# A change to a kernel

A Trainium2 kernel in Tile. Each change is traced through the code before it is run; then its result is given, and at the end why.

## The inputs

From the reference program:

~~~python
D_MODEL = 1024
BATCH = 1
SEQ = 256
DEPTH = 1
MOBA_HEADS = 8
MOBA_HEAD_DIM = 64
MOBA_WIDTH = MOBA_HEADS * MOBA_HEAD_DIM
MOBA_ROT_DIM = MOBA_HEAD_DIM // 4
MOBA_BLOCK = 256
MOBA_TOPK = 3
MOBA_Q_CHUNK = 128
MLA_HEADS = 8
MLA_NOPE = 64
MLA_ROPE = 32
MLA_V = 64
MLA_Q_LORA = 384
MLA_KV_LORA = 256
MLA_WIDTH = MLA_HEADS * MLA_V
MLA_Q_BLOCK = 128
ROPE_THETA = 500000.0
D_FF = 4 * D_MODEL
EPS = 1e-6
IN_WIDTH = 3 * MOBA_WIDTH + MLA_Q_LORA + MLA_KV_LORA + MLA_ROPE + 2 * D_MODEL
DEPTH_2 = 2
N_MIXERS = 2
HG_HEADS = 8
HG_DK = D_MODEL // HG_HEADS
HG_DV = D_MODEL // HG_HEADS
HG_KDIM = HG_HEADS * HG_DK
HG_VDIM = HG_HEADS * HG_DV
HG_CHUNK = 64
N_HGRN = (DEPTH_2 + 1) // 2
LRU_WIDTH = D_MODEL
LRU_BLOCKS = 4
LRU_BW = LRU_WIDTH // LRU_BLOCKS
CONV_WIDTH = 4
LRU_C = 8.0
N_LRU = DEPTH_2 // 2
D_FF_2 = ((8 * D_MODEL // 3 + 255) // 256) * 256
_drawn_inputs = setup_inputs
def setup_inputs(seed=0):
    out = dict(first_inputs(seed))
    for name, value in second_inputs(seed + 1).items():
        if name != "x":
            out[name + "_2"] = value
    return out
def setup_inputs(seed=0):
    import zlib
    import numpy as np
    out = dict(_drawn_inputs(seed))
    spreads = {}
    factors = {'b_gate': 8.0,
     'norm_mix_2': 3.044,
     'norm_ffn_2': 4.676,
     'norm_final_2': 8.176,
     'hgrn_lb_2': 8.0,
     'hgrn_norm_2': 7.107,
     'lru_conv_b_2': 14.922,
     'lru_ba_2': 64.0,
     'lru_bx_2': 64.0}
    for name, (base, spread) in spreads.items():
        noise = np.random.default_rng([zlib.crc32(name.encode()), seed]).standard_normal(out[name].shape)
        drawn = base * np.exp(spread * noise) if base else spread * noise
        out[name] = __import__('jax').numpy.asarray(drawn.astype(out[name].dtype))
    for name, factor in factors.items():
        out[name] = (out[name] * factor).astype(out[name].dtype)
    return out
~~~

## The kernel

This version passes the check below. Parts that the changes do not touch are left out, as marked.

~~~python
import math
from contextlib import ExitStack
import concourse.bass as bass
import concourse.tile as tile
from concourse import mybir
from concourse._compat import with_exitstack
import concourse._compat as _compat
def _warn_once_fixed(msg, *args, **kwargs):
    kwargs.pop("level", None)
    pass
_compat.warn_once_per_call_stack = _warn_once_fixed
_compat.log.warn_once_per_call_stack = _warn_once_fixed
try:
    import concourse.bass as _b
    _b.log.warn_once_per_call_stack = _warn_once_fixed
except Exception:
    pass
F32 = mybir.dt.float32
F32R = mybir.dt.float32r
BF16 = mybir.dt.bfloat16
I32 = mybir.dt.int32
U8 = mybir.dt.uint8
AF = mybir.ActivationFunctionType
ALU = mybir.AluOpType
AX = mybir.AxisListType
P = 128
D = 1024
S = 256
NF = 22
EPS = 1e-6
NEG = -1.0e30
LEVELS = (1, 2, 4, 8, 16, 32, 64)
C_ID, C_CAUSAL, C_LEVEL = 0, 128, 256
C_FREQ = C_LEVEL + 64 * len(LEVELS)
C_SIGN = C_FREQ + 48
C_END = C_SIGN + 48
# ... lines 37 to 39 left out
def tile_two_blocks(ctx: ExitStack, tc: tile.TileContext, io: dict, out: bass.AP):
    nc = tc.nc
    te, act, dve, pool, sp = nc.tensor, nc.scalar, nc.vector, nc.gpsimd, nc.sync
    cst = ctx.enter_context(tc.tile_pool(name="cst", bufs=1))
    wst = ctx.enter_context(tc.tile_pool(name="wst", bufs=3))
    whp = ctx.enter_context(tc.tile_pool(name="whp", bufs=4))
    wlp = ctx.enter_context(tc.tile_pool(name="wlp", bufs=4))
    big = ctx.enter_context(tc.tile_pool(name="big", bufs=23))
    mid = ctx.enter_context(tc.tile_pool(name="mid", bufs=5))
    rows = ctx.enter_context(tc.tile_pool(name="rows", bufs=2))
    sml = ctx.enter_context(tc.tile_pool(name="sml", bufs=8))
    psum = ctx.enter_context(tc.tile_pool(name="psum", bufs=1, space=bass.MemoryType.PSUM))
    serial = [0]
    def _n(p):
        serial[0] += 1
        return f"{p}{serial[0]}"
    def slot(shape, dt=F32):
        return big.tile(shape, dt, name=_n("b"), tag="b")
    def half(shape, dt=F32):
        return mid.tile(shape, dt, name=_n("m"), tag="m")
    def small(shape, dt=F32):
        return sml.tile(shape, dt, name=_n("s"), tag="s")
    def bank(shape, tag, bufs):
        return psum.tile(shape, F32, name=_n("p"), tag=tag, bufs=bufs)
    def pmm(shape):
        return bank(shape, "mm", 4)
    def paux(shape):
        return bank(shape, "aux", 2)
    def ptp(shape):
        return bank(shape, "tp", 2)
    con = cst.tile([P, C_END], F32, name="con")
    vec = cst.tile([P, V_END], F32, name="vec")
    pos_i = cst.tile([P, 2], I32, name="pos_i")
    ident = con[:, C_ID:C_ID + P]
    def row(name, n=D, off=0):
        r = rows.tile([P, n], F32, name=_n("r"), tag="r")
        a = io[name]
        sp.dma_start(r, bass.AP(tensor=a.tensor, offset=a.offset + off, ap=[[0, P], [1, n]]))
        return r
    x = []
    for t in range(2):
        xt = slot([P, D])
        sp.dma_start(xt, io["x"][t])
        x.append(xt)
    sp.dma_start(con, io["con"])
    g_mix = row("g_pre_mix")
    sp.dma_start(pos_i, io["pos"])
    sp.dma_start(vec, io["vec"])
    neg_half = cst.tile([P, 8], F32, name="neg_half")
    dve.memset(neg_half, -0.5)
    half_pi = cst.tile([P, 1], F32, name="half_pi")
    dve.memset(half_pi, math.pi / 2)
    ident_b = cst.tile([P, P], BF16, name="ident_b")
    dve.tensor_copy(ident_b, ident)
    causal_b = cst.tile([P, P], BF16, name="causal_b")
    dve.tensor_copy(causal_b, con[:, C_CAUSAL:C_CAUSAL + P])
    lmask = cst.tile([P, 64 * len(LEVELS)], U8, name="lmask")
    dve.tensor_copy(lmask, con[:, C_LEVEL:C_LEVEL + 64 * len(LEVELS)])
    dmask = cst.tile([P, P], U8, name="dmask")
    dve.tensor_copy(dmask, ident)
    def weights(name, i):
        a = io[name]
        n = a.shape[2]
        st = wst.tile([P, n], F32, name=_n("w"), tag="w")
        sp.dma_start(st, a[i])
        hi = whp.tile([P, n], F32R, name=_n("wh"), tag="wh")
        lo = wlp.tile([P, n], F32R, name=_n("wl"), tag="wl")
        h = n // 2
        for p in range(2):
            s = slice(p * h, (p + 1) * h)
            act.activation(hi[:, s], st[:, s], AF.Copy)
            dve.tensor_tensor(lo[:, s], st[:, s], hi[:, s].bitcast(F32), op=ALU.subtract)
        return hi, lo
    class Split:
        def __init__(self, nk, per=4):
            self.per = per
            self.parts = [(slot([P, min(per, nk - k), S], F32R), slot([P, min(per, nk - k), S], F32R))
                          for k in range(0, nk, per)]
        def h(self, k, c=slice(0, S)):
            return self.parts[k // self.per][0][:, k % self.per, c]
        def l(self, k, c=slice(0, S)):
            return self.parts[k // self.per][1][:, k % self.per, c]
        def write(self, k0, n, src, c=slice(0, S)):
            hi, lo = self.parts[k0 // self.per]
            k = k0 % self.per
            h = hi[:, k:k + n, c]
            act.activation(h, src, AF.Copy)
            dve.tensor_tensor(lo[:, k:k + n, c], src, h.bitcast(F32), op=ALU.subtract)
    def three(o, sh, sl, mh, ml, start, stop):
        te.matmul(o, sh, mh, start=start, stop=False)
        te.matmul(o, sh, ml, start=False, stop=False)
        te.matmul(o, sl, mh, start=False, stop=stop)
    def tok(t):
        return slice(t * P, (t + 1) * P)
    def gemm_tok(X, name, c0, nk, n, kpc):
        ps = [pmm([P, n]) for _ in range(2)]
        for c in range(nk // kpc):
            hi, lo = weights(name, c0 + c)
            hv = hi.rearrange("p (k n) -> p k n", n=n)
            lv = lo.rearrange("p (k n) -> p k n", n=n)
            for t in range(2):
                for kk in range(kpc):
                    k = c * kpc + kk
                    three(ps[t], X.h(k, tok(t)), X.l(k, tok(t)), hv[:, kk], lv[:, kk], k == 0, k == nk - 1)
        return ps
    def gemm_feat(X, name, c, nk=8, ps=None):
        hi, lo = weights(name, c)
        ps = ps if ps is not None else pmm([P, 2, S])
        hv = hi.rearrange("p (m k n) -> p m k n", m=2, k=nk)
        lv = lo.rearrange("p (m k n) -> p m k n", m=2, k=nk)
        for m in range(2):
            for k in range(nk):
                te.matmul(ps[:, m], hv[:, m, k], X.h(k), start=k == 0, stop=False)
                te.matmul(ps[:, m], hv[:, m, k], X.l(k), start=False, stop=False)
                te.matmul(ps[:, m], lv[:, m, k], X.h(k), start=False, stop=k == nk - 1)
        return ps
    class Outer:
        def __init__(self, name, nk):
            self.name, self.nk, self.k = name, nk, 0
            self.ps = None
        def add(self, c, ops):
            if self.ps is None:
                self.ps = [[pmm([P, 512]) for _ in range(2)] for _ in range(2)]
            hi, lo = weights(self.name, c)
            hv = hi.rearrange("p (k n) -> p k n", k=2)
            lv = lo.rearrange("p (k n) -> p k n", k=2)
            for t in range(2):
                for kk in range(2):
                    k = 2 * c + kk
                    xh, xl = ops[kk]
                    f, e = k == 0, k == self.nk - 1
                    o = self.ps[t]
                    ns = [slice(0, 512), slice(512, 1024)]
                    for n in range(2):
                        te.matmul(o[n], xh[:, tok(t)], hv[:, kk, ns[n]], start=f, stop=False)
                    for n in range(2):
                        te.matmul(o[n], xh[:, tok(t)], lv[:, kk, ns[n]], start=False, stop=False)
                    for n in range(2):
                        te.matmul(o[n], xl[:, tok(t)], hv[:, kk, ns[n]], start=False, stop=e)
    def rstd_of(ms, n):
        r = small([P, n])
        pool.tensor_scalar(r, ms, EPS, None, op0=ALU.add)
        pool.tensor_tensor(r, r, neg_half[:, :n], op=ALU.pow)
        return r
    def rstd_row(src, width):
        srcs = src if isinstance(src, list) else [src]
        ms = small([P, len(srcs)])
        for i, s in enumerate(srcs):
            junk = half(list(s.shape)) if s.shape[-1] <= 512 else slot(list(s.shape))
            act.activation(junk, s, AF.Square, scale=1.0 / math.sqrt(width), accum_out=ms[:, i:i + 1])
        if len(srcs) == 1:
            return rstd_of(ms, 1)
        m2 = small([P, 1])
        pool.tensor_tensor(m2, ms[:, 0:1], ms[:, 1:2], op=ALU.add)
        return rstd_of(m2, 1)
    def transpose_in(X, src, nk, t, k0=0):
        for g in range(0, nk, 4):
            n = min(4, nk - g)
            pt = ptp([P, n, P])
            for i in range(n):
                te.transpose(pt[:, i], src[:, (g + i) * P:(g + i + 1) * P], ident)
            X.write(k0 + g, n, pt, tok(t))
    def norm_feat(x, g):
        X = Split(8)
        for t in range(2):
            r = rstd_row(x[t], D)
            xn = slot([P, D])
            dve.scalar_tensor_tensor(xn, x[t], r, g, op0=ALU.mult, op1=ALU.mult)
            transpose_in(X, xn, 8, t)
        return X
    def add_normed(x, ps, g):
        xo = []
        for t in range(2):
            r = rstd_row(ps[t], D)
            o = slot([P, D])
            for n in range(2):
                s = slice(n * 512, (n + 1) * 512)
                dve.scalar_tensor_tensor(o[:, s], ps[t][n], r, g[:, s], op0=ALU.mult, op1=ALU.mult)
                pool.tensor_tensor(o[:, s], o[:, s], x[t][:, s], op=ALU.add)
            xo.append(o)
        return xo
    def add_plain(x, ps):
        xo = []
        for t in range(2):
            o = slot([P, D])
            for n in range(2):
                s = slice(n * 512, (n + 1) * 512)
                dve.tensor_tensor(o[:, s], ps[t][n], x[t][:, s], op=ALU.add)
            xo.append(o)
        return xo
    h = norm_feat(x, g_mix)
    pos_f = cst.tile([P, 2], F32, name="pos_f")
# ... lines 232 to 235 left out
    MAGIC = 1.5 * 2 ** 23
    ang = cst.tile([P, 2, 48], F32, name="ang")
    k1 = cst.tile([P, 2, 48], F32, name="k1")
    k2 = cst.tile([P, 2, 48], F32, name="k2")
# ... lines 240 to 252 left out
    sin_t = cst.tile([P, 2, 48], F32, name="sin_t")
    cos_t = cst.tile([P, 2, 48], F32, name="cos_t")
# ... lines 255 to 258 left out
    lbs = cst.tile([P, 8], F32, name="lbs")
    oml = cst.tile([P, 8], F32, name="oml")
    sp8 = cst.tile([P, 3, 8], F32, name="sp8")
    def small_tables():
# ... lines 263 to 288 left out
        for i, f in enumerate((-8.0, -16.0, 8.0)):
            dve.tensor_scalar(sp8[:, i], q, f, None, op0=ALU.mult)
    def rope(dst, src, nh, r, t):
        o = 0 if r == 16 else 16
        hf = r // 2
        c = cos_t[:, t, o:o + r][:, None].to_broadcast([P, nh, r])
        s0 = sin_t[:, t, o:o + hf][:, None].to_broadcast([P, nh, hf])
        s1 = sin_t[:, t, o + hf:o + r][:, None].to_broadcast([P, nh, hf])
        a, b = half([P, nh, r]), half([P, nh, r])
        pool.tensor_tensor(a, src, c, op=ALU.mult)
        pool.tensor_tensor(b[:, :, :hf], src[:, :, hf:], s0, op=ALU.mult)
        pool.tensor_tensor(b[:, :, hf:], src[:, :, :hf], s1, op=ALU.mult)
        if dst.shape[1] != nh:
            n = dst.shape[1]
            pool.tensor_tensor(dst, a.to_broadcast([P, n, r]), b.to_broadcast([P, n, r]), op=ALU.add)
        else:
            pool.tensor_tensor(dst, a, b, op=ALU.add)
    gq = row("g_q_norm", 384)
    gkv = row("g_kv_norm", 256)
    ps_q = gemm_tok(h, "w_cq", 0, 8, 384, 4)
    ps_kv = gemm_tok(h, "w_ckv", 0, 8, 288, 4)
    kr = []
    cqT, ckvT = Split(3), Split(2)
    kcat = [[slot([P, D])[:, :768].rearrange("p (h d) -> p h d", d=96) for _ in range(2)] for _ in range(1)][0]
    for t in range(2):
        r = rstd_row(ps_q[t], 384)
        cn = half([P, 384])
        dve.scalar_tensor_tensor(cn, ps_q[t], r, gq, op0=ALU.mult, op1=ALU.mult)
# ... lines 317 to 324 left out
    def qkv(i, ropes):
        ps = gemm_tok(h, "w_qkv", 2 * i, 8, 512, 4)
        o = slot([P, 2, 512])
        for t in range(2):
            act.activation(o[:, t], ps[t], AF.Copy)
            if ropes:
                v = o[:, t].rearrange("p (h d) -> p h d", d=64)[:, :, :16]
                rope(v, v, 8, 16, t)
        return o
    def moba_t(o):
        T = slot([P, 4, S])
        for t in range(2):
            pt = ptp([P, 4, P])
            for j in range(4):
                te.transpose(pt[:, j], o[:, t, j * P:(j + 1) * P], ident)
            dve.tensor_copy(T[:, :, tok(t)], pt)
        return T
    q_a = qkv(0, True)
    k_a = qkv(1, True)
    QT = moba_t(q_a)
    KT = moba_t(k_a)
# ... lines 346 to 348 left out
        ps = gemm_tok(cqT, "w_uq", n, 3, 384, 3)
        for t in range(2):
            act.activation(qb[t][:, 4 * n:4 * n + 4], ps[t].rearrange("p (h d) -> p h d", d=96), AF.Copy)
    for t in range(2):
        rope(qb[t][:, :, 64:96], qb[t][:, :, 64:96], 8, 32, t)
    v_b = slot([P, 2, 512])
    ukh, ukl = weights("w_ukv", 0)
    for n in range(2):
        for t in range(2):
            ps = pmm([P, 512])
            for k in range(2):
                c = slice((2 * n + k) * 512, (2 * n + k + 1) * 512)
                three(ps, ckvT.h(k, tok(t)), ckvT.l(k, tok(t)), ukh[:, c], ukl[:, c], k == 0, k == 1)
            kv = ps.rearrange("p (h d) -> p h d", d=128)
            act.activation(kcat[t][:, 4 * n:4 * n + 4, :64], kv[:, :, :64], AF.Copy)
            dve.tensor_copy(v_b[:, t, n * 256:(n + 1) * 256].rearrange("p (h d) -> p h d", d=64), kv[:, :, 64:])
    def mla_t(o):
        T = [slot([P, 4, S]) for _ in range(2)]
        for g in range(2):
            for t in range(2):
                pt = ptp([P, 4, P])
                for j in range(4):
                    te.transpose(pt[:96, j], o[t][:, 4 * g + j], ident)
                dve.tensor_copy(T[g][:96, :, tok(t)], pt[:96])
        return T
    QBT = mla_t(qb)
    KBT = mla_t(kcat)
    def attention(qk, v, scale):
        O = Split(4)
# ... lines 378 to 414 left out
    def qk_moba(hd):
        e = hd % 2
        return QT[e * 64:(e + 1) * 64, hd // 2], KT[e * 64:(e + 1) * 64, hd // 2]
    def qk_mla(hd):
        return QBT[hd // 4][:96, hd % 4], KBT[hd // 4][:96, hd % 4]
    OA = attention(qk_moba, v_a, 64 ** -0.5)
    small_tables()
    OB = attention(qk_mla, v_b, 96 ** -0.5)
    gates = [slot([P, 2, 2, S]) for _ in range(4)]
    for j in range(8):
        ps = gemm_feat(h, "w_gate", j)
        for ab in range(2):
# ... lines 427 to 430 left out
    g_post = row("g_post_mix")
    g_mlp = row("g_pre_mlp")
    M = Split(8)
    mix_out = Outer("w_out", 8)
    for c in range(4):
        hi, lo = weights("w_branch", c)
        hv = hi.rearrange("p (m a k n) -> p m a k n", m=2, a=2, k=4)
        lv = lo.rearrange("p (m a k n) -> p m a k n", m=2, a=2, k=4)
        mg = half([P, 2, S])
        for m in range(2):
            ps = paux([P, 2, S])
            for ab, O in enumerate((OA, OB)):
                for k in range(4):
                    te.matmul(ps[:, ab], hv[:, m, ab, k], O.h(k), start=k == 0, stop=False)
                    te.matmul(ps[:, ab], hv[:, m, ab, k], O.l(k), start=False, stop=False)
                    te.matmul(ps[:, ab], lv[:, m, ab, k], O.h(k), start=False, stop=k == 3)
            pr = half([P, 2, S])
            dve.tensor_tensor(pr, ps, gates[c][:, m], op=ALU.mult)
            dve.tensor_tensor(mg[:, m], pr[:, 0], pr[:, 1], op=ALU.add)
        M.write(2 * c, 2, mg)
    for c in range(4):
        mix_out.add(c, [(M.h(2 * c + i), M.l(2 * c + i)) for i in range(2)])
    x = add_normed(x, mix_out.ps, g_post)
    h = norm_feat(x, g_mlp)
    g_pmlp = row("g_post_mlp")
    down = Outer("w_down", 32)
    pend = []
    for j in range(16):
        ps = gemm_feat(h, "w_up", j, ps=paux([P, 2, S]))
        r = half([P, 2, S])
        act.activation(r, ps, AF.Relu)
        m = Split(2)
        pool.tensor_tensor(r, r, r, op=ALU.mult)
        m.write(0, 2, r)
        pend.append((j, m))
        if len(pend) > 1:
            i, m = pend.pop(0)
            down.add(i, [(m.h(0), m.l(0)), (m.h(1), m.l(1))])
    for i, m in pend:
        down.add(i, [(m.h(0), m.l(0)), (m.h(1), m.l(1))])
    x = add_normed(x, down.ps, g_pmlp)
    def swiglu(x, l):
        h = norm_feat(x, row("norm_ffn", off=l * D))
        o = Outer("w_fout%d" % l, NF)
        pend = []
        parts = []
        for j in range(NF):
            ps = gemm_feat(h, "w_fin%d" % l, j, ps=paux([P, 2, S]))
            g = half([P, S])
            act.activation(g, ps[:, 0], AF.Silu)
            if j % 2 == 0:
                m = Split(2)
            dve.tensor_tensor(g, ps[:, 1], g, op=ALU.mult)
            m.write(j % 2, 1, g[:, None])
            parts.append((m.h(j % 2), m.l(j % 2)))
            if j >= 2 and j % 2 == 0:
                o.add(j // 2 - 1, parts[j - 2:j])
        o.add(NF // 2 - 1, parts[NF - 2:])
        return add_plain(x, o.ps)
    h = norm_feat(x, row("norm_mix"))
    fT, qT, kT = ([slot([P, 4, S]) for _ in range(2)] for _ in range(3))
    for c in range(4):
        ps = gemm_feat(h, "w_hgf", c)
        sg, sn = half([P, 2, S]), half([P, 2, S])
        act.activation(sg, ps, AF.Sigmoid)
        act.activation(sn, ps, AF.Sigmoid, scale=-1.0)
# ... lines 497 to 501 left out
    for c in range(4):
        ps = gemm_feat(h, "w_hgq", c)
        act.activation(qT[c // 2][:, 2 * (c % 2):2 * (c % 2) + 2], ps, AF.Silu)
    v = [slot([P, D]) for _ in range(2)]
    for n in range(2):
        ps = gemm_tok(h, "w_hgv", 2 * n, 8, 512, 4)
        for t in range(2):
            act.activation(v[t][:, n * 512:(n + 1) * 512], ps[t], AF.Copy)
    gT = [slot([P, 4, S]) for _ in range(2)]
    G = Split(8)
    Ad, Ax = [], []
    for g in range(2):
        q, k, f = qT[g], kT[g], fT[g]
        A = slot([P, 4, 2, P])
# ... lines 516 to 527 left out
    T = list(fT)
# ... lines 529 to 551 left out
    O = [[None, None], [None, None]]
    for g in range(2):
        ps = paux([P, 4, P])
        for i in range(4):
            te.matmul(ps[:, i], kT[g][:, i, tok(0)], qT[g][:, i, tok(1)], start=True, stop=True)
        A = half([P, 4, P])
# ... lines 558 to 576 left out
        ps = gemm_feat(h, "w_hgg", c)
        act.activation(gT[c // 2][:, 2 * (c % 2):2 * (c % 2) + 2], ps, AF.Silu)
    mix_out = Outer("w_hgo", 8)
    for t in range(2):
        for g in range(2):
# ... lines 582 to 585 left out
            dve.scalar_tensor_tensor(og, pt, vec[:, V_HNORM:V_HNORM + 1], gT[g][:, :, tok(t)],
                                     op0=ALU.mult, op1=ALU.mult)
            G.write(4 * g, 4, og, tok(t))
    for c in range(4):
        mix_out.add(c, [(G.h(2 * c + i), G.l(2 * c + i)) for i in range(2)])
    x = add_plain(x, mix_out.ps)
    x = swiglu(x, 0)
    h = norm_feat(x, row("norm_mix", off=D))
    UC = Split(8)
    uc = [slot([P, 4, S]) for _ in range(2)]
    for c in range(4):
        ps = gemm_feat(h, "w_lu", c)
        for m in range(2):
# ... lines 599 to 602 left out
            for d in (1, 2, 3):
                dve.scalar_tensor_tensor(u[:, d:], ps[:, m, :S - d], cw(3 - d), u[:, d:],
                                         op0=ALU.mult, op1=ALU.add)
        UC.write(2 * c, 2, uc[c // 2][:, 2 * (c % 2):2 * (c % 2) + 2])
    rr, ig = ([slot([P, 4, S]) for _ in range(2)] for _ in range(2))
    for c in range(2):
        hi, lo = weights("w_ax", c)
        hv = hi.rearrange("p (b a m k n) -> p b a m k n", b=2, a=2, m=2, k=2)
        lv = lo.rearrange("p (b a m k n) -> p b a m k n", b=2, a=2, m=2, k=2)
        for b in range(2):
            for a, (dst, vb) in enumerate(((rr, V_BA), (ig, V_BX))):
                ps = pmm([P, 2, S])
                for m in range(2):
                    for k in range(2):
                        kk = 4 * c + 2 * b + k
                        te.matmul(ps[:, m], hv[:, b, a, m, k], UC.h(kk), start=k == 0, stop=False)
                        te.matmul(ps[:, m], hv[:, b, a, m, k], UC.l(kk), start=False, stop=False)
                        te.matmul(ps[:, m], lv[:, b, a, m, k], UC.h(kk), start=False, stop=k == 1)
# ... lines 621 to 638 left out
    mix_out = Outer("w_lo", 8)
    G = Split(8)
    for c in range(4):
        ps = gemm_feat(h, "w_ly", c)
# ... lines 643 to 646 left out
    for c in range(4):
        mix_out.add(c, [(G.h(2 * c + i), G.l(2 * c + i)) for i in range(2)])
    x = add_plain(x, mix_out.ps)
    x = swiglu(x, 1)
    g = row("norm_final")
    for t in range(2):
        r = rstd_row(x[t], D)
        o = slot([P, D])
        dve.scalar_tensor_tensor(o, x[t], r, g, op0=ALU.mult, op1=ALU.mult)
        sp.dma_start(out[0, tok(t)], o)
def _constants(np):
    c = np.zeros((P, C_END), np.float32)
    i = np.arange(P)
    c[:, C_ID:C_ID + P] = np.eye(P)
    c[:, C_CAUSAL:C_CAUSAL + P] = np.where(i[None, :] > i[:, None], NEG, 0.0)
    for n, s in enumerate(LEVELS):
        j = np.arange(64)
        m = ((i[:, None] // (2 * s)) == (j[None, :] // s)) & ((i[:, None] // s) % 2 == 0)
        c[:, C_LEVEL + 64 * n:C_LEVEL + 64 * (n + 1)] = m
    o = C_FREQ
    for r in (16, 32):
        f = np.float32(500000.0) ** (-np.arange(r // 2, dtype=np.float32) * np.float32(2.0 / r))
        c[:, o:o + r] = np.concatenate([f, f])
        c[:, C_SIGN + o - C_FREQ:C_SIGN + o - C_FREQ + r] = np.repeat([-1.0, 1.0], r // 2)
        o += r
    return c
def _layout(np, i):
    def tok(w, kpc, n):
        K, N = w.shape
        a = w.reshape(K // (128 * kpc), kpc, 128, N // n, n).transpose(3, 0, 2, 1, 4)
        return a.reshape(-1, 128, kpc * n)
    def feat(w):
        K, M = w.shape
        return w.reshape(K // 128, 128, M // 256, 2, 128).transpose(2, 1, 3, 0, 4).reshape(M // 256, 128, -1)
    def pair(w):
        K, M = w.shape
        return w.reshape(K // 128, 128, 2, M // 256, 128).transpose(3, 1, 2, 0, 4).reshape(M // 256, 128, -1)
    def col(v):
        return v.reshape(-1, 128).T
# ... lines 686 to 694 left out
    a["w_cq"] = tok(w[:, 1536:1920], 4, 384)
    a["w_ckv"] = tok(w[:, 1920:2208], 4, 288)
    a["w_qkv"] = tok(w[:, :1536], 4, 512)
    a["w_gate"] = pair(w[:, 2208:])
    a["w_uq"] = tok(i["w_uq"][0], 3, 384)
    a["w_ukv"] = i["w_ukv"][0].reshape(2, 128, 2, 512).transpose(1, 2, 0, 3).reshape(1, 128, 2048)
    br = np.stack([i["w_branch_a"][0], i["w_branch_b"][0]]).reshape(2, 4, 128, 4, 2, 128)
    a["w_branch"] = br.transpose(3, 2, 4, 0, 1, 5).reshape(4, 128, 2048)
    a["w_out"] = tok(i["w_out"][0], 2, D)
    a["w_up"] = feat(i["w_up"][0])
    a["w_down"] = tok(i["w_down"][0], 2, D)
    hw = i["hgrn_w_in_2"][0]
    a["w_hgq"] = feat(hw[:, :1024])
    a["w_hgf"] = feat(hw[:, 1024:2048])
    a["w_hgv"] = tok(hw[:, 2048:3072], 4, 512)
    a["w_hgg"] = feat(hw[:, 3072:])
    a["w_hgo"] = tok(i["hgrn_w_out_2"][0], 2, D)
    lw = i["lru_w_in_2"][0]
    a["w_ly"] = feat(lw[:, :1024])
    a["w_lu"] = feat(lw[:, 1024:])
    ax = np.stack([i["lru_wa_2"][0], i["lru_wx_2"][0]]).reshape(2, 2, 2, 2, 128, 2, 128)
    a["w_ax"] = ax.transpose(1, 4, 2, 0, 5, 3, 6).reshape(2, 128, 2048)
    a["w_lo"] = tok(i["lru_w_out_2"][0], 2, D)
    for l in range(2):
        a["w_fin%d" % l] = pair(i["ffn_w_in_2"][l])
        a["w_fout%d" % l] = tok(i["ffn_w_out_2"][l], 2, D)
# ... lines 721 to 725 left out
def kernel(**inputs):
# ... lines 727 to 732 left out
    arrays, io = {}, {}
    for name, a in _layout(_np, {k: _np.asarray(v) for k, v in inputs.items()}).items():
        a = _np.ascontiguousarray(a)
        arrays[f"in_{name}_dram"] = a
        io[name] = nc.dram_tensor(f"in_{name}_dram", a.shape, _mybir.dt.from_np(a.dtype), kind="ExternalInput").ap()
    out = nc.dram_tensor("out_0_dram", (1, S, D), _mybir.dt.float32, kind="ExternalOutput").ap()
# ... lines 739 to 743 left out
~~~

## The check

Each version is built for the chip and then run in the instruction-level simulator with its race detector on. The run must end, and the outputs must be finite and agree with the reference within bounds. A version can fail by a data race, a semaphore race, a deadlock, NaN or inf, wrong values, a read of memory that it has not written, or a refusal by the build. The simulator fills memory that was never written with NaN and refuses most reads of bytes that still belong to an earlier tile. Tile gives a tile its slot at its first write; tiles of one tag take their slots in the order in which the code first writes them, while other ready work may be reordered; a deadlock over slots is found when the kernel is built.

## Change 1, to the kernel above

~~~diff
--- before.py
+++ after.py
@@ -29,6 +29,9 @@
 NF = 22
 EPS = 1e-6
 NEG = -1.0e30
+N_ST, N_W, N_BIG, N_MID = 4, 8, 22, 7
+HOLD = 3
+AHEAD = 3
 LEVELS = (1, 2, 4, 8, 16, 32, 64)
 C_ID, C_CAUSAL, C_LEVEL = 0, 128, 256
 C_FREQ = C_LEVEL + 64 * len(LEVELS)
@@ -41,11 +44,11 @@
     nc = tc.nc
     te, act, dve, pool, sp = nc.tensor, nc.scalar, nc.vector, nc.gpsimd, nc.sync
     cst = ctx.enter_context(tc.tile_pool(name="cst", bufs=1))
-    wst = ctx.enter_context(tc.tile_pool(name="wst", bufs=3))
-    whp = ctx.enter_context(tc.tile_pool(name="whp", bufs=4))
-    wlp = ctx.enter_context(tc.tile_pool(name="wlp", bufs=4))
-    big = ctx.enter_context(tc.tile_pool(name="big", bufs=23))
-    mid = ctx.enter_context(tc.tile_pool(name="mid", bufs=5))
+    wst = ctx.enter_context(tc.tile_pool(name="wst", bufs=N_ST))
+    whp = ctx.enter_context(tc.tile_pool(name="whp", bufs=N_W))
+    wlp = ctx.enter_context(tc.tile_pool(name="wlp", bufs=N_W))
+    big = ctx.enter_context(tc.tile_pool(name="big", bufs=N_BIG))
+    mid = ctx.enter_context(tc.tile_pool(name="mid", bufs=N_MID))
     rows = ctx.enter_context(tc.tile_pool(name="rows", bufs=2))
     sml = ctx.enter_context(tc.tile_pool(name="sml", bufs=8))
     psum = ctx.enter_context(tc.tile_pool(name="psum", bufs=1, space=bass.MemoryType.PSUM))
@@ -76,11 +79,14 @@
         a = io[name]
         sp.dma_start(r, bass.AP(tensor=a.tensor, offset=a.offset + off, ap=[[0, P], [1, n]]))
         return r
-    x = []
-    for t in range(2):
-        xt = slot([P, D])
-        sp.dma_start(xt, io["x"][t])
-        x.append(xt)
+    def load_x():
+        x = []
+        for t in range(2):
+            xt = slot([P, D])
+            sp.dma_start(xt, io["x"][t])
+            x.append(xt)
+        return x
+    x = load_x()
     sp.dma_start(con, io["con"])
     g_mix = row("g_pre_mix")
     sp.dma_start(pos_i, io["pos"])
@@ -104,16 +110,14 @@
         sp.dma_start(st, a[i])
         hi = whp.tile([P, n], F32R, name=_n("wh"), tag="wh")
         lo = wlp.tile([P, n], F32R, name=_n("wl"), tag="wl")
-        h = n // 2
-        for p in range(2):
-            s = slice(p * h, (p + 1) * h)
-            act.activation(hi[:, s], st[:, s], AF.Copy)
-            dve.tensor_tensor(lo[:, s], st[:, s], hi[:, s].bitcast(F32), op=ALU.subtract)
+        act.activation(hi, st, AF.Copy)
+        dve.tensor_tensor(lo, st, hi.bitcast(F32), op=ALU.subtract)
         return hi, lo
     class Split:
         def __init__(self, nk, per=4):
             self.per = per
-            self.parts = [(slot([P, min(per, nk - k), S], F32R), slot([P, min(per, nk - k), S], F32R))
+            new = slot if min(per, nk) > 2 else half
+            self.parts = [(new([P, min(per, nk - k), S], F32R), new([P, min(per, nk - k), S], F32R))
                           for k in range(0, nk, per)]
         def h(self, k, c=slice(0, S)):
             return self.parts[k // self.per][0][:, k % self.per, c]
@@ -131,51 +135,63 @@
         te.matmul(o, sl, mh, start=False, stop=stop)
     def tok(t):
         return slice(t * P, (t + 1) * P)
-    def gemm_tok(X, name, c0, nk, n, kpc):
+    def gemm_tok(X, name, c0, nk, n, kpc, order=(0, 1)):
         ps = [pmm([P, n]) for _ in range(2)]
-        for c in range(nk // kpc):
-            hi, lo = weights(name, c0 + c)
-            hv = hi.rearrange("p (k n) -> p k n", n=n)
-            lv = lo.rearrange("p (k n) -> p k n", n=n)
-            for t in range(2):
-                for kk in range(kpc):
-                    k = c * kpc + kk
-                    three(ps[t], X.h(k, tok(t)), X.l(k, tok(t)), hv[:, kk], lv[:, kk], k == 0, k == nk - 1)
+        w = [weights(name, c0 + c) for c in range(nk // kpc)]
+        for t in order:
+            for k in range(nk):
+                hi, lo = w[k // kpc]
+                c = slice((k % kpc) * n, (k % kpc + 1) * n)
+                three(ps[t], X.h(k, tok(t)), X.l(k, tok(t)), hi[:, c], lo[:, c], k == 0, k == nk - 1)
         return ps
     def gemm_feat(X, name, c, nk=8, ps=None):
-        hi, lo = weights(name, c)
         ps = ps if ps is not None else pmm([P, 2, S])
-        hv = hi.rearrange("p (m k n) -> p m k n", m=2, k=nk)
-        lv = lo.rearrange("p (m k n) -> p m k n", m=2, k=nk)
         for m in range(2):
+            hi, lo = weights(name, 2 * c + m)
+            hv = hi.rearrange("p (k n) -> p k n", k=nk)
+            lv = lo.rearrange("p (k n) -> p k n", k=nk)
             for k in range(nk):
-                te.matmul(ps[:, m], hv[:, m, k], X.h(k), start=k == 0, stop=False)
-                te.matmul(ps[:, m], hv[:, m, k], X.l(k), start=False, stop=False)
-                te.matmul(ps[:, m], lv[:, m, k], X.h(k), start=False, stop=k == nk - 1)
+                te.matmul(ps[:, m], hv[:, k], X.h(k), start=k == 0, stop=False)
+                te.matmul(ps[:, m], hv[:, k], X.l(k), start=False, stop=False)
+                te.matmul(ps[:, m], lv[:, k], X.h(k), start=False, stop=k == nk - 1)
         return ps
+    def gemm_ahead(X, name, n, use):
+        w = [[weights(name, 2 * c + i) for i in range(2)] for c in range(n)]
+        for t in range(2):
+            for c in range(n):
+                ps = paux([P, 256])
+                for k in range(8):
+                    hi, lo = w[c][k // 4]
+                    s = slice((k % 4) * 256, (k % 4 + 1) * 256)
+                    three(ps, X.h(k, tok(t)), X.l(k, tok(t)), hi[:, s], lo[:, s], k == 0, k == 7)
+                use(c, t, ps)
     class Outer:
         def __init__(self, name, nk):
-            self.name, self.nk, self.k = name, nk, 0
+            self.name, self.nk = name, nk
             self.ps = None
-        def add(self, c, ops):
+            self.late = []
+        def part(self, t, k, w, xh, xl):
+            hi, lo = w
+            f, e = k == 0, k == self.nk - 1
+            ns = [slice(0, 512), slice(512, 1024)]
+            for n in range(2):
+                te.matmul(self.ps[t][n], xh[:, tok(t)], hi[:, ns[n]], start=f, stop=False)
+            for n in range(2):
+                te.matmul(self.ps[t][n], xh[:, tok(t)], lo[:, ns[n]], start=False, stop=False)
+            for n in range(2):
+                te.matmul(self.ps[t][n], xl[:, tok(t)], hi[:, ns[n]], start=False, stop=e)
+        def add(self, k, xh, xl):
             if self.ps is None:
                 self.ps = [[pmm([P, 512]) for _ in range(2)] for _ in range(2)]
-            hi, lo = weights(self.name, c)
-            hv = hi.rearrange("p (k n) -> p k n", k=2)
-            lv = lo.rearrange("p (k n) -> p k n", k=2)
-            for t in range(2):
-                for kk in range(2):
-                    k = 2 * c + kk
-                    xh, xl = ops[kk]
-                    f, e = k == 0, k == self.nk - 1
-                    o = self.ps[t]
-                    ns = [slice(0, 512), slice(512, 1024)]
-                    for n in range(2):
-                        te.matmul(o[n], xh[:, tok(t)], hv[:, kk, ns[n]], start=f, stop=False)
-                    for n in range(2):
-                        te.matmul(o[n], xh[:, tok(t)], lv[:, kk, ns[n]], start=False, stop=False)
-                    for n in range(2):
-                        te.matmul(o[n], xl[:, tok(t)], hv[:, kk, ns[n]], start=False, stop=e)
+            w = weights(self.name, k)
+            self.part(0, k, w, xh, xl)
+            if k < self.nk - 2 * HOLD:
+                self.part(1, k, w, xh, xl)
+            else:
+                self.late.append((k, w, xh, xl))
+        def finish(self):
+            for k, w, xh, xl in self.late:
+                self.part(1, k, w, xh, xl)
     def rstd_of(ms, n):
         r = small([P, n])
         pool.tensor_scalar(r, ms, EPS, None, op0=ALU.add)
@@ -199,35 +215,37 @@
             for i in range(n):
                 te.transpose(pt[:, i], src[:, (g + i) * P:(g + i + 1) * P], ident)
             X.write(k0 + g, n, pt, tok(t))
-    def norm_feat(x, g):
-        X = Split(8)
+    def norm_tile(X, xt, g, t):
+        r = rstd_row(xt, D)
+        xn = slot([P, D])
+        for n in range(2):
+            s = slice(n * 512, (n + 1) * 512)
+            dve.scalar_tensor_tensor(xn[:, s], xt[:, s], r, g[:, s], op0=ALU.mult, op1=ALU.mult)
+        transpose_in(X, xn, 8, t)
+    def residual(x, o, g_post, g_next, last=None):
+        X = Split(8) if g_next is not None else None
+        new = []
         for t in range(2):
-            r = rstd_row(x[t], D)
-            xn = slot([P, D])
-            dve.scalar_tensor_tensor(xn, x[t], r, g, op0=ALU.mult, op1=ALU.mult)
-            transpose_in(X, xn, 8, t)
-        return X
-    def add_normed(x, ps, g):
-        xo = []
-        for t in range(2):
-            r = rstd_row(ps[t], D)
-            o = slot([P, D])
+            if t:
+                o.finish()
+            xt = slot([P, D])
+            r = rstd_row(o.ps[t], D) if g_post is not None else None
             for n in range(2):
                 s = slice(n * 512, (n + 1) * 512)
-                dve.scalar_tensor_tensor(o[:, s], ps[t][n], r, g[:, s], op0=ALU.mult, op1=ALU.mult)
-                pool.tensor_tensor(o[:, s], o[:, s], x[t][:, s], op=ALU.add)
-            xo.append(o)
-        return xo
-    def add_plain(x, ps):
-        xo = []
-        for t in range(2):
-            o = slot([P, D])
-            for n in range(2):
-                s = slice(n * 512, (n + 1) * 512)
-                dve.tensor_tensor(o[:, s], ps[t][n], x[t][:, s], op=ALU.add)
-            xo.append(o)
-        return xo
-    h = norm_feat(x, g_mix)
+                if r is not None:
+                    dve.scalar_tensor_tensor(xt[:, s], o.ps[t][n], r, g_post[:, s], op0=ALU.mult, op1=ALU.mult)
+                    dve.tensor_tensor(xt[:, s], xt[:, s], x[t][:, s], op=ALU.add)
+                else:
+                    dve.tensor_tensor(xt[:, s], o.ps[t][n], x[t][:, s], op=ALU.add)
+            new.append(xt)
+            if X is not None:
+                norm_tile(X, xt, g_next, t)
+            else:
+                last(t, xt)
+        return new, X
+    h = Split(8)
+    for t in range(2):
+        norm_tile(h, x[t], g_mix, t)
     pos_f = cst.tile([P, 2], F32, name="pos_f")
     dve.tensor_copy(pos_f, pos_i)
     C1 = 6.28125
@@ -305,10 +323,10 @@
             pool.tensor_tensor(dst, a, b, op=ALU.add)
     gq = row("g_q_norm", 384)
     gkv = row("g_kv_norm", 256)
-    ps_q = gemm_tok(h, "w_cq", 0, 8, 384, 4)
-    ps_kv = gemm_tok(h, "w_ckv", 0, 8, 288, 4)
+    ps_q = gemm_tok(h, "w_cq", 0, 8, 384, 2)
+    ps_kv = gemm_tok(h, "w_ckv", 0, 8, 288, 2)
     kr = []
-    cqT, ckvT = Split(3), Split(2)
+    cqT, ckvT = Split(3), Split(2, per=2)
     kcat = [[slot([P, D])[:, :768].rearrange("p (h d) -> p h d", d=96) for _ in range(2)] for _ in range(1)][0]
     for t in range(2):
         r = rstd_row(ps_q[t], 384)
@@ -323,7 +341,7 @@
         act.activation(k_[:, 0], ps_kv[t][:, 256:288], AF.Copy)
         rope(kcat[t][:, :, 64:96], k_, 1, 32, t)
     def qkv(i, ropes):
-        ps = gemm_tok(h, "w_qkv", 2 * i, 8, 512, 4)
+        ps = gemm_tok(h, "w_qkv", 4 * i, 8, 512, 2)
         o = slot([P, 2, 512])
         for t in range(2):
             act.activation(o[:, t], ps[t], AF.Copy)
@@ -352,12 +370,12 @@
     for t in range(2):
         rope(qb[t][:, :, 64:96], qb[t][:, :, 64:96], 8, 32, t)
     v_b = slot([P, 2, 512])
-    ukh, ukl = weights("w_ukv", 0)
     for n in range(2):
+        ukh, ukl = weights("w_ukv", n)
         for t in range(2):
             ps = pmm([P, 512])
             for k in range(2):
-                c = slice((2 * n + k) * 512, (2 * n + k + 1) * 512)
+                c = slice(k * 512, (k + 1) * 512)
                 three(ps, ckvT.h(k, tok(t)), ckvT.l(k, tok(t)), ukh[:, c], ukl[:, c], k == 0, k == 1)
             kv = ps.rearrange("p (h d) -> p h d", d=128)
             act.activation(kcat[t][:, 4 * n:4 * n + 4, :64], kv[:, :, :64], AF.Copy)
@@ -430,64 +448,96 @@
         act.activation(gates[j], gates[j], AF.Sigmoid)
     g_post = row("g_post_mix")
     g_mlp = row("g_pre_mlp")
+    x = load_x()
     M = Split(8)
     mix_out = Outer("w_out", 8)
     for c in range(4):
-        hi, lo = weights("w_branch", c)
-        hv = hi.rearrange("p (m a k n) -> p m a k n", m=2, a=2, k=4)
-        lv = lo.rearrange("p (m a k n) -> p m a k n", m=2, a=2, k=4)
         mg = half([P, 2, S])
         for m in range(2):
+            hi, lo = weights("w_branch", 2 * c + m)
+            hv = hi.rearrange("p (a k n) -> p a k n", a=2, k=4)
+            lv = lo.rearrange("p (a k n) -> p a k n", a=2, k=4)
             ps = paux([P, 2, S])
             for ab, O in enumerate((OA, OB)):
                 for k in range(4):
-                    te.matmul(ps[:, ab], hv[:, m, ab, k], O.h(k), start=k == 0, stop=False)
-                    te.matmul(ps[:, ab], hv[:, m, ab, k], O.l(k), start=False, stop=False)
-                    te.matmul(ps[:, ab], lv[:, m, ab, k], O.h(k), start=False, stop=k == 3)
+                    te.matmul(ps[:, ab], hv[:, ab, k], O.h(k), start=k == 0, stop=False)
+                    te.matmul(ps[:, ab], hv[:, ab, k], O.l(k), start=False, stop=False)
+                    te.matmul(ps[:, ab], lv[:, ab, k], O.h(k), start=False, stop=k == 3)
             pr = half([P, 2, S])
             dve.tensor_tensor(pr, ps, gates[c][:, m], op=ALU.mult)
             dve.tensor_tensor(mg[:, m], pr[:, 0], pr[:, 1], op=ALU.add)
         M.write(2 * c, 2, mg)
-    for c in range(4):
-        mix_out.add(c, [(M.h(2 * c + i), M.l(2 * c + i)) for i in range(2)])
-    x = add_normed(x, mix_out.ps, g_post)
-    h = norm_feat(x, g_mlp)
+    for k in range(8):
+        mix_out.add(k, M.h(k), M.l(k))
+    x, h = residual(x, mix_out, g_post, g_mlp)
+    def square_relu(dst, ps):
+        r = half(list(ps.shape))
+        act.activation(r, ps, AF.Relu)
+        dve.tensor_tensor(dst, r, r, op=ALU.mult)
     g_pmlp = row("g_post_mlp")
     down = Outer("w_down", 32)
+    ms = {}
+    def up_ahead(c, t, ps):
+        if t == 0:
+            ms[c] = Split(2, per=2)
+        m = half([P, 256])
+        square_relu(m, ps)
+        transpose_in(ms[c], m, 2, t)
+    gemm_ahead(h, "w_upa", AHEAD, up_ahead)
     pend = []
-    for j in range(16):
-        ps = gemm_feat(h, "w_up", j, ps=paux([P, 2, S]))
-        r = half([P, 2, S])
-        act.activation(r, ps, AF.Relu)
-        m = Split(2)
-        pool.tensor_tensor(r, r, r, op=ALU.mult)
-        m.write(0, 2, r)
-        pend.append((j, m))
-        if len(pend) > 1:
-            i, m = pend.pop(0)
-            down.add(i, [(m.h(0), m.l(0)), (m.h(1), m.l(1))])
-    for i, m in pend:
-        down.add(i, [(m.h(0), m.l(0)), (m.h(1), m.l(1))])
-    x = add_normed(x, down.ps, g_pmlp)
-    def swiglu(x, l):
-        h = norm_feat(x, row("norm_ffn", off=l * D))
+    for j in range(AHEAD, 16):
+        ps = gemm_feat(h, "w_up", j - AHEAD, ps=paux([P, 2, S]))
+        m = half([P, 2, S])
+        square_relu(m, ps)
+        ms[j] = Split(2, per=2)
+        ms[j].write(0, 2, m)
+        for i in sorted(i for i in ms if i < j):
+            m = ms.pop(i)
+            for q in range(2):
+                down.add(2 * i + q, m.h(q), m.l(q))
+    for i, m in ms.items():
+        for q in range(2):
+            down.add(2 * i + q, m.h(q), m.l(q))
+    x, h = residual(x, down, g_pmlp, row("norm_mix"))
+    def swiglu(x, h, l, g_next, last=None):
         o = Outer("w_fout%d" % l, NF)
-        pend = []
-        parts = []
-        for j in range(NF):
-            ps = gemm_feat(h, "w_fin%d" % l, j, ps=paux([P, 2, S]))
+        ms = {}
+        def ahead(c, t, ps):
+            if t == 0 and c % 2 == 0:
+                ms[c // 2] = Split(2, per=2)
+            g = half([P, P])
+            act.activation(g, ps[:, :P], AF.Silu)
+            dve.tensor_tensor(g, ps[:, P:], g, op=ALU.mult)
+            pt = ptp([P, 1, P])
+            te.transpose(pt[:, 0], g, ident)
+            ms[c // 2].write(c % 2, 1, pt, tok(t))
+        gemm_ahead(h, "w_fina%d" % l, AHEAD, ahead)
+        for j in range(AHEAD, NF):
+            ps = gemm_feat(h, "w_fin%d" % l, j - AHEAD, ps=paux([P, 2, S]))
             g = half([P, S])
             act.activation(g, ps[:, 0], AF.Silu)
+            dve.tensor_tensor(g, ps[:, 1], g, op=ALU.mult)
             if j % 2 == 0:
-                m = Split(2)
-            dve.tensor_tensor(g, ps[:, 1], g, op=ALU.mult)
-            m.write(j % 2, 1, g[:, None])
-            parts.append((m.h(j % 2), m.l(j % 2)))
-            if j >= 2 and j % 2 == 0:
-                o.add(j // 2 - 1, parts[j - 2:j])
-        o.add(NF // 2 - 1, parts[NF - 2:])
-        return add_plain(x, o.ps)
-    h = norm_feat(x, row("norm_mix"))
+                ms[j // 2] = Split(2, per=2)
+            ms[j // 2].write(j % 2, 1, g[:, None])
+            for i in sorted(i for i in ms if 2 * i + 1 < j):
+                m = ms.pop(i)
+                for q in range(2):
+                    o.add(2 * i + q, m.h(q), m.l(q))
+        for i, m in ms.items():
+            for q in range(2):
+                o.add(2 * i + q, m.h(q), m.l(q))
+        return residual(x, o, None, g_next, last)
+    v = [slot([P, D]) for _ in range(2)]
+    w = [weights("w_hgv", i) for i in range(8)]
+    for t in range(2):
+        for n in range(2):
+            ps = pmm([P, 512])
+            for k in range(8):
+                hi, lo = w[4 * n + k // 2]
+                c = slice((k % 2) * 512, (k % 2 + 1) * 512)
+                three(ps, h.h(k, tok(t)), h.l(k, tok(t)), hi[:, c], lo[:, c], k == 0, k == 7)
+            act.activation(v[t][:, n * 512:(n + 1) * 512], ps, AF.Copy)
     fT, qT, kT = ([slot([P, 4, S]) for _ in range(2)] for _ in range(3))
     for c in range(4):
         ps = gemm_feat(h, "w_hgf", c)
@@ -502,11 +552,6 @@
     for c in range(4):
         ps = gemm_feat(h, "w_hgq", c)
         act.activation(qT[c // 2][:, 2 * (c % 2):2 * (c % 2) + 2], ps, AF.Silu)
-    v = [slot([P, D]) for _ in range(2)]
-    for n in range(2):
-        ps = gemm_tok(h, "w_hgv", 2 * n, 8, 512, 4)
-        for t in range(2):
-            act.activation(v[t][:, n * 512:(n + 1) * 512], ps[t], AF.Copy)
     gT = [slot([P, 4, S]) for _ in range(2)]
     G = Split(8)
     Ad, Ax = [], []
@@ -586,15 +631,14 @@
             dve.scalar_tensor_tensor(og, pt, vec[:, V_HNORM:V_HNORM + 1], gT[g][:, :, tok(t)],
                                      op0=ALU.mult, op1=ALU.mult)
             G.write(4 * g, 4, og, tok(t))
-    for c in range(4):
-        mix_out.add(c, [(G.h(2 * c + i), G.l(2 * c + i)) for i in range(2)])
-    x = add_plain(x, mix_out.ps)
-    x = swiglu(x, 0)
-    h = norm_feat(x, row("norm_mix", off=D))
+    for k in range(8):
+        mix_out.add(k, G.h(k), G.l(k))
+    x, h = residual(x, mix_out, None, row("norm_ffn"))
+    x, h = swiglu(x, h, 0, row("norm_mix", off=D))
     UC = Split(8)
     uc = [slot([P, 4, S]) for _ in range(2)]
-    for c in range(4):
-        ps = gemm_feat(h, "w_lu", c)
+    us = {}
+    def conv(c, ps):
         for m in range(2):
             j = 2 * c + m
             u = uc[j // 4][:, j % 4]
@@ -604,20 +648,32 @@
                 dve.scalar_tensor_tensor(u[:, d:], ps[:, m, :S - d], cw(3 - d), u[:, d:],
                                          op0=ALU.mult, op1=ALU.add)
         UC.write(2 * c, 2, uc[c // 2][:, 2 * (c % 2):2 * (c % 2) + 2])
+    def u_ahead(c, t, ps):
+        if t == 0:
+            us[c] = pmm([P, 2, S])
+        u = half([P, 256])
+        act.activation(u, ps, AF.Copy)
+        for m in range(2):
+            te.transpose(us[c][:, m, tok(t)], u[:, m * P:(m + 1) * P], ident)
+        if t:
+            conv(c, us[c])
+    gemm_ahead(h, "w_lua", AHEAD, u_ahead)
+    for c in range(AHEAD, 4):
+        conv(c, gemm_feat(h, "w_lu", c - AHEAD))
     rr, ig = ([slot([P, 4, S]) for _ in range(2)] for _ in range(2))
     for c in range(2):
-        hi, lo = weights("w_ax", c)
-        hv = hi.rearrange("p (b a m k n) -> p b a m k n", b=2, a=2, m=2, k=2)
-        lv = lo.rearrange("p (b a m k n) -> p b a m k n", b=2, a=2, m=2, k=2)
         for b in range(2):
+            hi, lo = weights("w_ax", 2 * c + b)
+            hv = hi.rearrange("p (a m k n) -> p a m k n", a=2, m=2, k=2)
+            lv = lo.rearrange("p (a m k n) -> p a m k n", a=2, m=2, k=2)
             for a, (dst, vb) in enumerate(((rr, V_BA), (ig, V_BX))):
                 ps = pmm([P, 2, S])
                 for m in range(2):
                     for k in range(2):
                         kk = 4 * c + 2 * b + k
-                        te.matmul(ps[:, m], hv[:, b, a, m, k], UC.h(kk), start=k == 0, stop=False)
-                        te.matmul(ps[:, m], hv[:, b, a, m, k], UC.l(kk), start=False, stop=False)
-                        te.matmul(ps[:, m], lv[:, b, a, m, k], UC.h(kk), start=False, stop=k == 1)
+                        te.matmul(ps[:, m], hv[:, a, m, k], UC.h(kk), start=k == 0, stop=False)
+                        te.matmul(ps[:, m], hv[:, a, m, k], UC.l(kk), start=False, stop=False)
+                        te.matmul(ps[:, m], lv[:, a, m, k], UC.h(kk), start=False, stop=k == 1)
                 for m in range(2):
                     j = 4 * c + 2 * b + m
                     act.activation(dst[c][:, 2 * b + m], ps[:, m], AF.Sigmoid, bias=vec[:, vb + j:vb + j + 1])
@@ -644,16 +700,18 @@
         act.activation(y, ps, AF.Gelu_apprx_tanh)
         dve.tensor_tensor(y, y, uc[c // 2][:, 2 * (c % 2):2 * (c % 2) + 2], op=ALU.mult)
         G.write(2 * c, 2, y)
-    for c in range(4):
-        mix_out.add(c, [(G.h(2 * c + i), G.l(2 * c + i)) for i in range(2)])
-    x = add_plain(x, mix_out.ps)
-    x = swiglu(x, 1)
-    g = row("norm_final")
-    for t in range(2):
-        r = rstd_row(x[t], D)
-        o = slot([P, D])
-        dve.scalar_tensor_tensor(o, x[t], r, g, op0=ALU.mult, op1=ALU.mult)
-        sp.dma_start(out[0, tok(t)], o)
+    for k in range(8):
+        mix_out.add(k, G.h(k), G.l(k))
+    x, h = residual(x, mix_out, None, row("norm_ffn", off=D))
+    g_fin = row("norm_final")
+    def final(t, xt):
+        r = rstd_row(xt, D)
+        for n in range(2):
+            s = slice(n * 512, (n + 1) * 512)
+            o = half([P, 512])
+            dve.scalar_tensor_tensor(o, xt[:, s], r, g_fin[:, s], op0=ALU.mult, op1=ALU.mult)
+            sp.dma_start(out[0, tok(t), s], o)
+    swiglu(x, h, 1, None, final)
 def _constants(np):
     c = np.zeros((P, C_END), np.float32)
     i = np.arange(P)
@@ -677,10 +735,10 @@
         return a.reshape(-1, 128, kpc * n)
     def feat(w):
         K, M = w.shape
-        return w.reshape(K // 128, 128, M // 256, 2, 128).transpose(2, 1, 3, 0, 4).reshape(M // 256, 128, -1)
+        return w.reshape(K // 128, 128, M // 128, 128).transpose(2, 1, 0, 3).reshape(M // 128, 128, -1)
     def pair(w):
         K, M = w.shape
-        return w.reshape(K // 128, 128, 2, M // 256, 128).transpose(3, 1, 2, 0, 4).reshape(M // 256, 128, -1)
+        return w.reshape(K, 2, M // 256, 128).transpose(0, 2, 1, 3).reshape(K, M)
     def col(v):
         return v.reshape(-1, 128).T
     w = i["w_in"][0]
@@ -692,32 +750,36 @@
     a["norm_mix"] = i["norm_mix_2"].reshape(-1)
     a["norm_ffn"] = i["norm_ffn_2"].reshape(-1)
     a["norm_final"] = i["norm_final_2"]
-    a["w_cq"] = tok(w[:, 1536:1920], 4, 384)
-    a["w_ckv"] = tok(w[:, 1920:2208], 4, 288)
-    a["w_qkv"] = tok(w[:, :1536], 4, 512)
-    a["w_gate"] = pair(w[:, 2208:])
+    a["w_cq"] = tok(w[:, 1536:1920], 2, 384)
+    a["w_ckv"] = tok(w[:, 1920:2208], 2, 288)
+    a["w_qkv"] = tok(w[:, :1536], 2, 512)
+    a["w_gate"] = feat(pair(w[:, 2208:]))
     a["w_uq"] = tok(i["w_uq"][0], 3, 384)
-    a["w_ukv"] = i["w_ukv"][0].reshape(2, 128, 2, 512).transpose(1, 2, 0, 3).reshape(1, 128, 2048)
+    a["w_ukv"] = tok(i["w_ukv"][0], 2, 512)
     br = np.stack([i["w_branch_a"][0], i["w_branch_b"][0]]).reshape(2, 4, 128, 4, 2, 128)
-    a["w_branch"] = br.transpose(3, 2, 4, 0, 1, 5).reshape(4, 128, 2048)
-    a["w_out"] = tok(i["w_out"][0], 2, D)
-    a["w_up"] = feat(i["w_up"][0])
-    a["w_down"] = tok(i["w_down"][0], 2, D)
+    a["w_branch"] = br.transpose(3, 4, 2, 0, 1, 5).reshape(8, 128, 1024)
+    a["w_out"] = tok(i["w_out"][0], 1, D)
+    a["w_up"] = feat(i["w_up"][0][:, AHEAD * 256:])
+    a["w_upa"] = tok(i["w_up"][0][:, :AHEAD * 256], 4, 256)
+    a["w_down"] = tok(i["w_down"][0], 1, D)
     hw = i["hgrn_w_in_2"][0]
     a["w_hgq"] = feat(hw[:, :1024])
     a["w_hgf"] = feat(hw[:, 1024:2048])
-    a["w_hgv"] = tok(hw[:, 2048:3072], 4, 512)
+    a["w_hgv"] = tok(hw[:, 2048:3072], 2, 512)
     a["w_hgg"] = feat(hw[:, 3072:])
-    a["w_hgo"] = tok(i["hgrn_w_out_2"][0], 2, D)
+    a["w_hgo"] = tok(i["hgrn_w_out_2"][0], 1, D)
     lw = i["lru_w_in_2"][0]
     a["w_ly"] = feat(lw[:, :1024])
-    a["w_lu"] = feat(lw[:, 1024:])
-    ax = np.stack([i["lru_wa_2"][0], i["lru_wx_2"][0]]).reshape(2, 2, 2, 2, 128, 2, 128)
-    a["w_ax"] = ax.transpose(1, 4, 2, 0, 5, 3, 6).reshape(2, 128, 2048)
-    a["w_lo"] = tok(i["lru_w_out_2"][0], 2, D)
+    a["w_lu"] = feat(lw[:, 1024 + AHEAD * 256:])
+    a["w_lua"] = tok(lw[:, 1024:1024 + AHEAD * 256], 4, 256)
+    ax = np.stack([i["lru_wa_2"][0], i["lru_wx_2"][0]]).reshape(2, 4, 2, 128, 2, 128)
+    a["w_ax"] = ax.transpose(1, 3, 0, 4, 2, 5).reshape(4, 128, 1024)
+    a["w_lo"] = tok(i["lru_w_out_2"][0], 1, D)
     for l in range(2):
-        a["w_fin%d" % l] = pair(i["ffn_w_in_2"][l])
-        a["w_fout%d" % l] = tok(i["ffn_w_out_2"][l], 2, D)
+        f = pair(i["ffn_w_in_2"][l])
+        a["w_fina%d" % l] = tok(f[:, :AHEAD * 256], 4, 256)
+        a["w_fin%d" % l] = feat(f[:, AHEAD * 256:])
+        a["w_fout%d" % l] = tok(i["ffn_w_out_2"][l], 1, D)
     a["vec"] = np.concatenate([col(v) for v in (
         i["b_gate"], i["hgrn_lb_2"][0], i["hgrn_lb_2"][1], i["lru_conv_w_2"], i["lru_conv_b_2"],
         i["lru_ba_2"], i["lru_bx_2"], i["lru_lambda_2"], i["hgrn_norm_2"])], axis=1)
~~~

### Trace

1. The diff, in order.
   - Constants `N_ST, N_W, N_BIG, N_MID = 4, 8, 22, 7`, `HOLD = 3`, `AHEAD = 3`. Tags "w" 3→4, "wh"/"wl" 4→8, "b" 23→22, "m" 5→7.
   - `load_x` is called at the start and again before `M`.
   - `weights` converts whole tiles, now at most 1152 wide.
   - `Split` with `min(per, nk) <= 2` takes its tiles from tag "m".
   - `gemm_tok` loads all chunks first; `gemm_feat` loads one half `m` at a time; `gemm_ahead` is new, with PSUM tag "aux".
   - `Outer` goes one k at a time and defers token tile 1 for the last 6 k.
   - `norm_tile` and `residual` replace `norm_feat`, `add_normed` and `add_plain`.
   - `w_cq`, `w_ckv`, `w_qkv`, `w_ukv`, `w_branch`, `w_ax` are cut to smaller chunks.
   - The up projection, swiglu and `w_lu` start with `gemm_ahead`; `w_hgv` moves earlier, holding 8 weight pairs.
   - The output goes out in 512-column halves.
   - `_layout` follows the new chunks.

2. Space. The widest weight is `w_uq`: 3*384 = 1152 columns, 4608 bytes. Weight pools: (4+8+8)*4608 = 92160. Tag "b": 22*4096 = 90112. Tag "m": 7*2048 = 14336. Rows: 8192. The printed constants (`con` 3200, `vec` about 388, five 384-byte angle tables, masks and small vectors) come to about 6.8 KB. Together about 211600 bytes, of about 208 KiB usable by the Trainium skill's SBUF page. The small tiles of `sml` and the left-out lines cannot be summed. The old total is 2048 bytes less by the same count, so no overflow follows from printed lines.

3. Layouts. New `feat` gives row block c, partition p, then (k, n): index `2 * c + m` in `gemm_feat` selects 128 output columns. `pair` interleaves the two halves per 256 columns, so m=0 is the first half and m=1 the second, as before. `feat(... [:, AHEAD * 256:])` is read with `j - AHEAD`. `tok(..., 4, 256)` yields for each 256-column group two K chunks of four, which `w[c][k // 4]` reads. These agree. For `w_hgv`, `tok(..., 2, 512)` orders n outermost, four chunks each, and `w[4 * n + k // 2]` matches. `w_ax` becomes index 2c+b with (a, m, k, n) inside: the axes (a, block, k, p, m, n) transposed by (1,3,0,4,2,5) give that.

4. Can `Outer` run out of weight slots? `if k < self.nk - 2 * HOLD` defers 6 pairs. Tag "wh" has 8, so at the last k all six are held and two are spare. `finish` reads them before any later `weights` call whose slot depends on them. For nk=8, k=0 and 1 run both token tiles, so `start=f` at k=0 covers tile 1. For nk=32, the first deferred k is 26. This closes.

5. `gemm_ahead` holds `w`: 3 groups of 2, six pairs in tag "wh" and six in "wl". Eight exist. The `w_hgv` block holds exactly 8 pairs, equal to the count, with no further weight needed before its matmuls. Staging tiles are released after the two conversions. Weight tags do not block here.

6. Tag "m" in the up projection. `ms[c] = Split(2, per=2)` evaluates `min(per, nk)` = 2, so `new` is `half`: one high and one low tile, both in tag "m". Each callback also makes `m = half([P, 256])`, and `square_relu` makes `r = half(list(ps.shape))`. How many coexist?
   - c=0, t=0: `r` is written first, then `m`, then `transpose_in` copies to PSUM and writes the high and low tiles. `r` is free after the multiply, `m` after the transposes.
   - c=1, t=0: two tiles of `ms[0]` are held; `r` and `m` make four; then two of `ms[1]` are written.
   - c=2, t=0: four are held; `r` and `m` make six; `ms[2]` takes two, with the slots of `r` and `m` becoming free. Afterwards six of seven are held.

7. c=0, t=1 follows. Are any of those six releasable? The `if t == 0` guard means the same three Splits are written again, in columns 128 to 255. Their readers, `down.add(2 * i + q, m.h(q), m.l(q))`, stand after `gemm_ahead`, and are reached only in the loop from `j = AHEAD`. So all six stay occupied. `act.activation(r, ps, AF.Relu)` takes slot seven. Then `dve.tensor_tensor(dst, r, r, op=ALU.mult)` must write `m`, a new tile of tag "m". It reads `r`, so `r` cannot be released before it executes. An eighth slot is required and `N_MID` is 7.

8. Could another order avoid this? `m` at c=0, t=1 waits for a slot. `r` waits to be read by the instruction writing `m`. `ms[0]` cannot be released before its t=1 write, which needs the transposes of that `m`; `ms[1]` and `ms[2]` need later `m` tiles, which come behind in the same tag's order. Every holder waits on this one instruction. Earlier tag users (`mg`, `pr`, `junk`) have no effect on the cycle: even with all of them released, six plus two exceed seven.

9. Does another ahead callback suffer likewise? In swiglu three c values make two Splits (`c % 2 == 0`), four slots, and `g` is multiplied in place: five. `u_ahead` keeps PSUM tag "mm" banks `us[0..2]`, three of four, plus one `u`. Both fit. The old up projection squared `r` in place; the new `square_relu` has a separate destination, which gives the extra tile.

10. Remaining places. `dve.tensor_tensor(xt, xt, x)` has SBUF operands, all starting at partition 0. `te.transpose(us[c][:, m, tok(t)], ...)` overwrites its 128 columns and has no accumulation to disturb. The second `load_x` writes fresh tiles before `residual` reads them. Attention is left out in part, so the count of tag "b" there cannot be completed.

11. Forecast. The cycle in tag "m" at the first t=1 callback of `gemm_ahead(h, "w_upa", AHEAD, up_ahead)` holds on every schedule: eight live tiles against seven slots. The space sum is close but does not show an overflow. The build is expected to stop with a slot deadlock.

Verdict before the run: it deadlocks (chance of passing: 4 in 100).

### Result

The version deadlocked.

~~~text
DeadlockException: Deadlock detected!
Tile r986_5476 (needed by I-5477, InstDMACopy from kernel.py::80) is waiting for a slot of tag 'r' of pool 'rows' (bufs=2); all of that tag's slots are held by r437_2279, r729_3968.
Tile m475_2450 (needed by I-2453, InstTensorTensor from kernel.py::476) is waiting for a slot of tag 'm' of pool 'mid' (bufs=7); all of that tag's slots are held by m457_2342, m458_2343, m463_2378, m464_2379, m469_2414, m470_2415, m476_2451.
Tile p486_2527 (needed by I-2534, InstMatmult from kernel.py::154) is waiting for a slot of tag 'aux' of pool 'psum' (bufs=2); all of that tag's slots are held by p478_2459, p482_2493.
Tile wh521_2711 (needed by I-2713, InstActivation from kernel.py::113) is waiting for a slot of tag 'wh' of pool 'whp' (bufs=8); all of that tag's slots are held by wh488_2530, wh491_2560, wh502_2602, wh505_2620, wh508_2638, wh511_2656, wh514_2674, wh517_2692.
Tile w537_2814 (needed by I-2815, InstDMACopy from kernel.py::110) is waiting for a slot of tag 'w' of pool 'wst' (bufs=4); all of that tag's slots are held by w520_2709, w523_2739, w530_2777, w533_2795.
If the tiles on a line above must be live at the same time, raise bufs= for their tag or give some of them another tag.
  line 801, in kernel: with _tile.TileContext(nc) as tc:
~~~

## Trying a fix

Steps 6 to 9 found this: m475_2450 is the destination `m` at c=0, t=1, m476_2451 is `r`, and the other six holders are the three Splits. Seven slots cannot hold eight tiles; squaring in place in `square_relu` removes one. The other waits stand behind it.

~~~diff
--- before.py
+++ after.py
@@ -472,7 +472,6 @@
     x, h = residual(x, mix_out, g_post, g_mlp)
     def square_relu(dst, ps):
-        r = half(list(ps.shape))
-        act.activation(r, ps, AF.Relu)
-        dve.tensor_tensor(dst, r, r, op=ALU.mult)
+        act.activation(dst, ps, AF.Relu)
+        dve.tensor_tensor(dst, dst, dst, op=ALU.mult)
     g_pmlp = row("g_post_mlp")
     down = Outer("w_down", 32)
~~~

Six Split tiles plus `m` make seven at t=1. At j=3, `ms[3]` waits for `ms[0]`, whose `down.add` matmuls depend on no new tag "m" tile, so they can go first. Late Splits leave one slot for `junk` and for the output halves. The space total is unchanged. The remaining risk is tag "b", cut to 22, across left-out lines, or a value error that the deadlock hid. Chance of passing: 82 in 100.

The patched version passed the check.

The patched version passed, which confirms that tag 'm' closes with one scratch tile per callback and that the cut to 22 'b' slots holds across the left-out lines; it was not run on a chip. The patch cures the fault. It gives up the separate destination of the square and returns to the old in-place form, while the rest of the change stays. A larger `bufs`, one of the message's ways, was not tried.

## Why change 1 failed

The deciding rule follows from the check's text and the message: a tile keeps its slot until its last use has run, so the tiles of tag 'm' that must be live together may not exceed `N_MID`. Before the change, `Split(2)` took its tiles from tag 'b' and the square was written over `r`. The held tiles and the scratch therefore did not meet in one tag. Each block's `down.add` also came soon after its Split was filled.

On a chip. The build stops while the instructions are being ordered, so no program exists and nothing reaches a chip.

The trace in hindsight. The forecast was right, by the real cause. Steps 7 and 8 decided it. Steps 2 and 10 stopped at left-out lines, for the space total and the tag 'b' count. The patched version, which keeps every pool size, settles both: the pools fit and 22 'b' slots suffice. It also bears out the weight-slot counts of steps 4 and 5, which it leaves unchanged. The trace named no second fault, and the run showed none.

To carry over. When a change moves long-lived tiles into the tag of short-lived scratch, or delays their readers, count the held tiles plus the source and destination of the next scratch instruction (one tile if it writes in place) against `bufs`. Do this where the most tiles are held: here at the second pass, when every Split tile already has its slot and still awaits its second write.
